# A change to a kernel

A Trainium2 kernel in raw Bass. Each change is traced through the code before it is run; then its result is given, and at the end why.

## The inputs

From the reference program:

~~~python
D_MODEL = 1024
BATCH = 1
SEQ = 512
DEPTH = 1
GLA_HEADS = 4
GLA_DK = 128
GLA_DV = 128
GLA_RANK = 16
GLA_TAU = 16.0
GLA_CHUNK = 64
CONV_CH = D_MODEL // 2
CONV_K = 3
SWA_Q_HEADS = 8
SWA_KV_HEADS = 2
SWA_HEAD_DIM = 64
SWA_WINDOW = 128
D_FF = 2816
FFN_CONV_K = 3
N_BRANCH = 3
EPS = 1e-6
MIX_SIZES = (
    GLA_HEADS * GLA_DK,
    GLA_HEADS * GLA_DK,
    GLA_HEADS * GLA_DV,
    GLA_HEADS * GLA_DV,
    GLA_RANK,
    CONV_CH,
    CONV_CH,
    CONV_CH,
    SWA_Q_HEADS * SWA_HEAD_DIM,
    SWA_KV_HEADS * SWA_HEAD_DIM,
    SWA_KV_HEADS * SWA_HEAD_DIM,
    N_BRANCH * D_MODEL,
)
D_IN_TOTAL = sum(MIX_SIZES)
N_META = 16
D_MIX = 2 * D_MODEL
HG_WIDTH = D_MIX // 2
HG_DK = 128
HG_HEADS = HG_WIDTH // 128
HG_DV = HG_WIDTH // HG_HEADS
HG_KEY = HG_HEADS * HG_DK
HG_CHUNK = 16
M2_WIDTH = D_MIX - HG_WIDTH
M2_HEADDIM = 64
M2_HEADS = M2_WIDTH // M2_HEADDIM
M2_STATE = 128
M2_GROUPS = 2
M2_HPG = M2_HEADS // M2_GROUPS
M2_GN = M2_GROUPS * M2_STATE
M2_CONV = 4
def setup_inputs(seed=0):
    out = dict(first_inputs(seed))
    for name, value in second_inputs(seed + 1).items():
        if name != "x":
            out[name + "_2"] = value
    return out
def setup_inputs(seed=0):
    import zlib
    import numpy as np
    out = dict(_drawn_inputs(seed))
    spreads = {}
    factors = {'gla_b_alpha': 8.0,
     'gla_norm_g': 7.108,
     'swa_sinks': 8.0,
     'g_ffn': 3.373,
     'hg_lb_logits_2': 8.0,
     'hg_norm_w_2': 3.248,
     'm2_conv_b_2': 3.42,
     'm2_d_2': 2.761,
     'ffn_conv_b_2': 4.798}
    for name, (base, spread) in spreads.items():
        noise = np.random.default_rng([zlib.crc32(name.encode()), seed]).standard_normal(out[name].shape)
        drawn = base * np.exp(spread * noise) if base else spread * noise
        out[name] = jnp.asarray(drawn.astype(out[name].dtype))
    for name, factor in factors.items():
        out[name] = (out[name] * factor).astype(out[name].dtype)
    return out
~~~

## The kernel

This version passes the check below. Parts that the changes do not touch are left out, as marked.

~~~python
from contextlib import ExitStack
import numpy as np
import concourse.bass as bass
from concourse import mybir
ALU = mybir.AluOpType
ACT = mybir.ActivationFunctionType
AXX = mybir.AxisListType.X
F32 = mybir.dt.float32
F32R = mybir.dt.float32r
I32 = mybir.dt.int32
P = 128
D = 1024
KD = D // P
SEQ = 512
META = 16
T2 = META + SEQ
BLK = 128
NBLK = SEQ // BLK
BANK = 512
EPS = 1e-6
GLA_H, GLA_C, GLA_RANK, GLA_TAU = 4, 64, 16, 16.0
SWA_G, SWA_T, SWA_HD, SWA_W = 2, 4, 64, 128
CONV_T = 4
FF = 2816
FT = FF // P
# ... lines 26 to 30 left out
USED = META - 2
UNIT = 128
PER = 8
RAW = 3
GA = KD * GLA_RANK
SPL = 3
AHEAD = SPL - 1
MERGE = [(m, br) for m in range(KD) for br in range(2)] + [(m, 2) for m in range(KD)]
# ... lines 39 to 59 left out
def plan():
    groups = []
    def full(kind, n, matrix, col, op="u", k=KD, k0=0, i0=0):
        groups.append((kind, n, [(matrix, k0 + i, col, op, i) for i in range(i0, i0 + k)]))
    o, at = {}, 0
# ... lines 65 to 86 left out
    hq, hf, hi, hg, mz, mx, mb, mc, dt = 0, 1024, 2048, 3072, 4096, 5120, 6144, 6400, 6656
# ... lines 88 to 95 left out
    for kind, t in SSM_ORDER:
# ... lines 97 to 107 left out
GROUPS, FIRST2 = plan()
NG = len(GROUPS)
FIRST_UNIT = [0]
# ... lines 111 to 114 left out
GROUP_OF = {(k, i): n for n, (k, i, _) in enumerate(GROUPS)}
ENDS = sorted({FIRST_UNIT[g + 1] - 1 for g in range(NG)}
              | {min(PER * (s + 1), len(UNITS)) - 1 for s in range(SLABS)})
END_NO = {u: n + 1 for n, u in enumerate(ENDS)}
# ... lines 119 to 123 left out
def slot_of(g):
    return g % SLOTS1 if g < FIRST2 else SLOTS1 + (g - FIRST2 + 1) % SLOTS2
# ... lines 126 to 133 left out
    kind = GROUPS[g][0]
    if g < FIRST2 or kind == "down2":
        return META, T2
    return (USED, T2) if kind in ("oh", "om", "up2", "hg", "mz") else (0, T2)
def base_of(g):
    n = columns(g)[1] - columns(g)[0]
    if g < FIRST2:
        return slot_of(g) * BANK
    first = 2 * BANK * (slot_of(g) - SLOTS1)
    return first if n <= BANK else first + BANK - halves(n)[0][1]
LINE = 64
def halves(n):
    half = 2 * -(-n // 4)
# ... lines 147 to 161 left out
def schedule():
    after = {g: [] for g in range(NG)}
# ... lines 164 to 189 left out
    last = GLA_H + HG_H - 1
# ... lines 191 to 193 left out
        after[g].sort(key=lambda s: s[0] == "prep")
# ... lines 195 to 199 left out
    for kind, which in (("wo", "g_ffn"), ("down", "norm1"), ("om", "norm2"), ("down2", "final")):
        at = [(1, k) if kind == "om" else k for k in range(KD)]
# ... lines 202 to 212 left out
    for where in [("mb", 0), ("mc", 0)] + SSM_ORDER:
# ... lines 214 to 232 left out
        at = after[GROUP_OF[where]]
        if where[0] == "om":
            at[0:0] = pieces
        else:
            early = [x for x in pieces if x[0] == "silu"]
            at[0:0] = early
            at.extend(x for x in pieces if x not in early)
    after[GROUP_OF[("mz", 0)]].append(("square_low", last))
    steps = [("ga_parts", 0)] + [("raw", ("g_mix", k)) for k in range(KD)] + [("slab", 0)]
    steps += [("square", ("g_mix", k)) for k in range(4)] + [("slab", 1)]
    steps += [("square", ("g_mix", k)) for k in range(4, KD)] + [("ga", 0)]
    for g in range(NG):
        if GROUPS[g][:2] == ("gv", 0):
            steps.append(("norm", "g_mix"))
        steps.append(("group", g))
# ... lines 248 to 257 stand in the diff
for _kind, _i in STEPS:
    _new = []
    if _kind == "head_d" and _i < GLA_H:
        _new = [("y", _i)]
    if _kind == "head_v":
        _new = [("v", _i - GLA_H)]
    if _kind == "ssm_v2":
        _new = [("v2", _i)]
    if _kind == "group":
        _k, _j, _ = GROUPS[_i]
        _new = {"cb": [("y", GLA_H + (_j if _k == "cb" else 0))], "y": [("m", _j[0])] if _k == "y" and _j[1] == 2 else [],
                "up": [("a", _j[0])] if _k == "up" and _j[1] else [],
                "up2": [("a2", _j[0])] if _k == "up2" and _j[1] else []}.get(_k, [])
    for _t in _new:
        TILE_NO[_t] = len(TILE_NO) + 1
# ... lines 273 to 278 left out
def program(nc, weights, w_ga, xT, metaT, params, consts, cmask, w_alpha, outT):
    with ExitStack() as ctx:
        def sb(name, shape, dt=F32, scope=ctx):
            return scope.enter_context(nc.sbuf_tensor(name, shape, dt))
        def sem(name):
            return ctx.enter_context(nc.semaphore(name))
        ps = ctx.enter_context(nc.psum_tensor("ps", [P, 8, BANK], F32))
        pf = ps[:].rearrange("p b n -> p (b n)")
        h_res = sb("h_res", [P, KD, T2])
# ... lines 288 to 290 left out
        w_hi = sb("w_hi", [P, SPL, PER * UNIT], F32R)
        w_lo = sb("w_lo", [P, SPL, PER * UNIT], F32R)
        par = sb("par", [P, NPAR])
        cst = sb("cst", [P, CW])
        ones = sb("ones", [P, P])
# ... lines 296 to 299 left out
        r_bc = sb("r_bc", [P, T2])
        gain1 = sb("gain1", [P, KD])
        full = sb("full", [P, 2, T2])
# ... lines 303 to 308 left out
        def pc(name, i=0, rows=P):
            return par[0:rows, PCOL[name] + i:PCOL[name] + i + 1]
        def carve(arena):
            at = [0]
# ... lines 313 to 335 left out
        a_hi = sb("a_hi", [P, FT, SEQ], F32R, s2)
        a_lo = sb("a_lo", [P, FT, SEQ], F32R, s2)
        ffn = sb("ffn", [P, 7, SEQ], F32, s2)
# ... lines 339 to 345 left out
        take, at = carve(arena1[:, :])
# ... lines 347 to 365 left out
        take, at = carve(arena2[:, :])
# ... lines 367 to 387 left out
        dt_t, ac_t, sp = (take(T2, at_=i * T2) for i in (3, 4, 9))
# ... lines 389 to 416 left out
        m_sq = take(2, T2, at_=o2)
        o2 += 2 * T2
        m_st = take(NBLK, P, at_=11 * T2)
        assert max(o2, hg_end) <= N3, (o2, hg_end, N3)
        par_in, cst_in, meta_in, alpha_in = sem("par_in"), sem("cst_in"), sem("meta_in"), sem("alpha_in")
        ga_in, ga_hi_ok, ga_lo_ok, ga_end, ga_ok = (sem("ga_" + x) for x in ("in", "hi", "lo", "end", "ok"))
        gain_in, x_in = sem("gain_in"), [sem(f"x_in{i}") for i in range(KD)]
        w_in = [sem(f"w_in{i}") for i in range(RAW)]
        w_hi_ok, w_lo_ok, unit_end = sem("w_hi_ok"), sem("w_lo_ok"), sem("unit_end")
        acc_free = [sem(f"acc_free{i}") for i in range(SLOTS1 + SLOTS2)]
        dve_chain, act_chain, zeroed = sem("dve_chain"), sem("act_chain"), sem("zeroed")
# ... lines 428 to 433 stand in the diff
        gate2_ok = sem("gate2_ok")
        gain1_ok, gate_ok, up_ok = sem("gain1_ok"), sem("gate_ok"), sem("up_ok")
        out_ok, out_done = sem("out_ok"), sem("out_done")
        tile_lo = sem("tile_lo")
        act_part, silu_ok, f_ok = sem("act_part"), sem("silu_ok"), sem("f_ok")
        negb_ok, lbd_ok, lbe_ok, lb_ok = sem("negb_ok"), sem("lbd_ok"), sem("lbe_ok"), sem("lb_ok")
        pa_ok, sp_ok, cum_ok, exp_ok, ready = (sem(x) for x in ("pa_ok", "sp_ok", "cum_ok", "exp_ok", "ready"))
        sq_hi_ok, sq_lo_ok = sem("head_square_hi"), sem("head_square_lo")
        sc_turned, sc_ok = sem("scores_turned"), sem("scores_ok")
        st_a, st_b, st_c, st_d = sem("st_a"), sem("st_b"), sem("st_c"), sem("st_d")
        attn_ok, tok_ok, state_ok, o_ok, r_ok = (sem(x) for x in ("attn_ok", "tok_ok", "state_ok", "o_ok", "r_ok"))
        sw_s, sw_m, sw_e, sw_p, sw_t, sw_pt, sw_o = (sem(f"swa_{x}") for x in
                                                     ("scores", "max", "exp", "prob", "turned", "probT", "out"))
        sv_t, sv_ok, sw_hi, sw_lo = sem("sv_turned"), sem("sv_ok"), sem("swa_hi"), sem("swa_lo")
        ssm_sem = {x: sem("ssm_" + x) for x in
# ... lines 449 to 451 left out
        def acc(g, rows=P):
            c0, c1 = columns(g)
            return pf[0:rows, base_of(g):base_of(g) + c1 - c0]
        def product_done(eng, g):
            eng.wait_ge(unit_end, group_end(g))
        def evacuated(eng, g):
            eng.wait_ge(acc_free[slot_of(g)], TURN[g] + 1)
        def sums(which):
            c0, c1 = norm_columns(which)
            first = 7 * BANK if c1 - c0 <= BANK else 7 * BANK - halves(c1 - c0)[0][1]
            return first, c1 - c0
        def residual_ready(eng, which, k):
            if which == "g_mix":
                eng.wait_ge(x_in[k], 16)
            elif which == "norm2":
                evacuated(eng, GROUP_OF[("om", (1, k))])
            else:
                evacuated(eng, GROUP_OF[({"g_ffn": "wo", "norm1": "down", "final": "down2"}[which], k)])
        def square_parts(n):
            if n < GLA_H:
                return g_osq, y_hi[:, n, :], y_lo[:, n, :]
            return h_osq[:, USED:], v_hi[:, n - GLA_H, :], v_lo[:, n - GLA_H, :]
        def main(v):
# ... lines 475 to 480 stand in the diff
            sp.dma_start(par[:, 0:KD], params[:, 0:KD]).then_inc(gain_in, 16)
            sp.dma_start(w_raw[:, RAW - 1, 0:GA], w_ga).then_inc(ga_in, 16)
            for k in range(KD):
                sp.dma_start(h_res[:, k, META:T2], x_v[:, k, :]).then_inc(x_in[k], 16)
            for s in range(SLABS):
                if s >= RAW:
                    sp.wait_ge(w_lo_ok, s - RAW + 1)
                if s == RAW - 1:
                    sp.wait_ge(ga_lo_ok, 1)
                n = min(PER, len(UNITS) - PER * s) * UNIT
                sp.dma_start(w_raw[:, s % RAW, 0:n], weights[s, :, 0:n]).then_inc(w_in[s % RAW], 16)
                if s == 0:
                    sp.dma_start(par[:, KD:], params[:, KD:]).then_inc(par_in, 16)
                if s == 2:
                    sp.dma_start(cst[:, :], consts[:, 0:CW]).then_inc(cst_in, 16)
                    sp.dma_start(seg64, consts[:, CW:CW + SEQ]).then_inc(cst_in, 16)
# ... lines 497 to 511 stand in the diff
                if t % 4 == 0:
                    return
                pool.wait_ge(ssm_sem["sq"], t + 1)
                if t % 4 > 1:
                    pool.wait_ge(ssm_sem["added"], 3 * (t // 4) + t % 4 - 1)
# ... lines 517 to 526 stand in the diff
            last_tiles()
        @block.tensor
        def _(pe):
            def mm(out, lhsT, rhs, start=True, stop=True):
                return nc.tensor.matmul(out, lhsT, rhs, start=start, stop=stop)
            def turn(out, x):
                k = x.shape[0]
                return nc.tensor.transpose(out, x, ident[0:k, 0:k])
            def group(g):
                kind, idx, units = GROUPS[g]
                c0, c1 = columns(g)
                if TURN[g]:
                    evacuated(pe, [k for k in range(g) if slot_of(k) == slot_of(g)][-1])
# ... lines 540 to 546 left out
                for n, (_, _, _, op, i) in enumerate(units):
# ... lines 548 to 551 left out
                    if n == 0 or u % PER == 0:
                        pe.wait_ge(w_lo_ok, s + 1)
                    if op == "u":
                        which = "g_mix" if g < GROUP_OF[("up", (0, 0))] else "g_ffn" if g < FIRST2 else (
                            "norm2" if kind == "up2" else "norm1")
                        hi, lo = u_hi[:, i, u_columns(which, c0, c1)], u_lo[:, i, u_columns(which, c0, c1)]
                        pe.wait_ge(u_lo_ok, KD * NORMS.index(which) + i + 1)
                    elif op[0] == "y":
                        hi, lo = y_hi[:, 4 * int(op[1]) + i, :], y_lo[:, 4 * int(op[1]) + i, :]
                        if op == "y2":
                            pe.wait_ge(sw_lo, SWA_G * NBLK)
                        else:
                            pe.wait_ge(tile_lo, TILE_NO[("y", 4 * int(op[1]) + i)])
                    elif op == "m":
                        hi, lo = m_hi[:, i, :], m_lo[:, i, :]
                        pe.wait_ge(tile_lo, TILE_NO[("m", i)])
                    elif op == "a":
                        hi, lo = a_hi[:, i, :], a_lo[:, i, :]
                        pe.wait_ge(tile_lo, TILE_NO[("a" if kind == "down" else "a2", i)])
                    else:
                        hi, lo = v_hi[:, i, c0 - USED:c1 - USED], v_lo[:, i, c0 - USED:c1 - USED]
                        pe.wait_ge(tile_lo, TILE_NO[("v" if kind == "oh" else "v2", i)])
                    wh, wl = w_hi[:, s % SPL, w:w + rows], w_lo[:, s % SPL, w:w + rows]
# ... lines 575 to 579 left out
                    if u in END_NO:
                        last.then_inc(unit_end, 1)
            def ga(_):
                pe.wait_ge(ga_lo_ok, 1)
                wh, wl = w_hi[:, SPL - 1, :], w_lo[:, SPL - 1, :]
                for k in range(KD):
                    at = u_columns("g_mix", META, T2)
                    hi, lo = u_hi[:, k, at], u_lo[:, k, at]
                    cols = slice(GLA_RANK * k, GLA_RANK * (k + 1))
                    pe.wait_ge(u_lo_ok, k + 1)
                    for j, (wt, x) in enumerate(((wh, hi), (wl, hi), (wh, lo))):
                        last = mm(ps[0:GLA_RANK, 6, :], wt[:, cols], x, start=(k == 0 and j == 0),
                                  stop=(k == KD - 1 and j == 2))
                last.then_inc(ga_end, 1)
# ... lines 594 to 605 stand in the diff
                if which == "norm1":
                    pe.wait_ge(meta_sum, 1)
                    mm(ps[:, 5, 0:META], ones[:, :], ffn[:, 4, 0:META])
                    mm(ps[:, 6, :], ones[:, :], r_bc[:, 0:SEQ])
                    pe.wait_ge(scaled_sum, 1)
                    mm(ps[:, 7, :], ones[:, :], ffn[:, 0, :]).then_inc(sum_ok, 1)
                    return
                for a, b in halves(n):
                    last = mm(pf[:, first + a:first + b], ones[:, :], r_bc[:, a:b])
                last.then_inc(sum_ok, 1)
            def prep(n):
                if n < GLA_H:
# ... lines 618 to 622 left out
                    mm(ps[:, 7, :], wal[0:GLA_RANK, n * P:(n + 1) * P], ga_sb[0:GLA_RANK, :]).then_inc(pa_ok, 1)
            def head_a(n):
# ... lines 625 to 633 left out
                for b in range(NBLK):
                    at = b * BLK
# ... lines 636 to 682 left out
            def head_d(n):
                gla = n < GLA_H
                pe.wait_ge(sq_lo_ok, n + 1)
                _, hi, lo = square_parts(n)
# ... lines 687 to 699 left out
            def swa_a(n):
# ... lines 701 to 708 left out
                for i in range(2):
                    for g in range(SWA_G):
                        lo = slice(SWA_HD * g, SWA_HD * (g + 1))
# ... lines 712 to 725 left out
            def swa_c(n):
# ... lines 727 to 730 left out
                for i in range(2):
                    js = range(1 if b == 0 else 0, 2)
                    at = (2 * th + i) * BLK
                    for j in js:
                        for g in range(SWA_G):
                            lo = slice(SWA_HD * g, SWA_HD * (g + 1))
# ... lines 737 to 749 left out
            def ssm_bc(g):
# ... lines 751 to 761 left out
                mm(ps[0:META, 7, 128:144], m_bc[g][:, 0:META], m_bc[2 + g][:, 0:META]).then_inc(S["bct"], 1)
# ... lines 763 to 791 left out
            def ssm_c(t):
# ... lines 793 to 795 left out
                for b in range(NBLK):
                    out = [ps[rows, 4, b * P:(b + 1) * P] for rows in side]
                    for i, rows in enumerate(side):
                        mm(out[i], m_xt[:, 0, b, rows], m_at[:, i, b, :], stop=False)
                    for i, rows in enumerate(side):
                        mm(out[i], m_st[:, b, rows], m_er[:, i, META + b * BLK:META + (b + 1) * BLK], start=False)
                for i, rows in enumerate(side):
                    last = mm(ps[rows, 7, 288:304], m_xtm[0:META, 0, rows], m_atm[0:META, i, :])
                last.then_inc(S["C"], 1)
            def ssm_sum(g):
                pe.wait_ge(S["added"], 3 * (g + 1))
                pe.wait_ge(S["attn"], 5 if g == 0 else M2_T)
                pe.wait_ge(S["state"], 5 if g == 0 else M2_T)
                mm(ps[:, 5, :], ones[:, :], m_sq[:, g, META:T2])
# ... lines 810 to 822 stand in the diff
            chain = [0]
            table = [None]
            def f(out, in_, func, **k):
                if func in (ACT.Tanh, ACT.Sigmoid, ACT.Silu):
                    table[0] = func
                return nc.scalar.activation(out, in_, func, **k)
            def exp_ln():
                if table[0] != "exp_ln":
                    nc.scalar.preload_act_table_set("natural_log_exp_and_others")
                    table[0] = "exp_ln"
            def link(ins):
                chain[0] += 1
                ins.then_inc(act_chain, 1)
                act.wait_ge(act_chain, chain[0])
            split = [0]
            def split_weights(g):
                split_until(min(SLABS, (FIRST_UNIT[g + 1] - 1) // PER + AHEAD + 1))
            def split_until(until):
                for s in range(split[0], until):
# ... lines 842 to 845 left out
                    if s >= SPL:
                        act.wait_ge(unit_end, slab_end(s - SPL))
                    f(w_hi[:, s % SPL, 0:n], w_raw[:, s % RAW, 0:n], ACT.Copy).then_inc(w_hi_ok, 1)
                split[0] = max(split[0], until)
            def group(g):
                split_weights(g)
                kind, i, _ = GROUPS[g]
                if kind in ("gr", "hg"):
                    if kind == "gr" and i:
                        act.wait_ge(tile_lo, TILE_NO[("y", GLA_H + i - 1)])
# ... lines 856 to 859 left out
                    f(c_a if kind == "gr" else h_thg[:, USED:], gate, ACT.Tanh, scale=0.5).then_inc(act_part, 1)
                elif kind == "hf":
                    evacuated(act, g)
                    f(f2[i % 2], f2[i % 2], ACT.Tanh, scale=0.5).then_inc(act_part, 1)
                elif kind == "hq":
# ... lines 865 to 867 left out
                    f(h_thq, q2[i % 2], ACT.Tanh, scale=0.5).then_inc(act_part, 1)
                elif kind == "gate" and i[1] != 1:
                    gate_tanh(g)
                elif kind in ("up", "up2"):
                    j, half = i
                    c = FT * half + j
                    a = "a" if kind == "up" else "a2"
                    if half:
                        act.wait_ge(up_ok, j + 1 + (0 if kind == "up" else FT))
                        f(ffn[:, 4 + j % 2, :], ffn[:, (j % 2) * 2, :], ACT.Silu).then_inc(silu_ok, 1)
                    dst = ffn[:, (j % 2) * 2 + half, :]
                    if j >= 2:
                        act.wait_ge(tile_lo, TILE_NO[(a, j - 2)])
                    evacuated(act, g)
                    x = full[:, g % 2, 0:columns(g)[1] - columns(g)[0]]
                    if kind == "up":
                        f(dst, x, ACT.Identity, scale=pc("fconv", 3 * c + 2)).then_inc(act_part, 1)
                    else:
                        f(dst, x[:, META - USED:], ACT.Identity, scale=pc("fconv2", 3 * c + 2),
                          bias=pc("fconvb2", c)).then_inc(act_part, 1)
                elif kind == "dt":
# ... lines 889 to 895 left out
                    f(sp[0:M2_R, :], sp[0:M2_R, :], ACT.Ln, bias=ones[0:M2_R, 0:1]).then_inc(ssm_sem["dt"], 1)
                elif kind == "mz":
# ... lines 898 to 900 left out
                    f(full[:, i % 2, USED:], m_z[i % 2][:, USED:], ACT.Tanh, scale=0.5).then_inc(act_part, 1)
# ... lines 902 to 904 left out
            def gate_tanh(g):
                gate = mrg[:, KD + MERGE.index(GROUPS[g][1]) % 2, :]
                evacuated(act, g)
                f(gate, gate, ACT.Tanh, scale=0.5).then_inc(gate_ok, 1)
# ... lines 909 to 914 left out
            def ga_parts(_):
                exp_ln()
                act.wait_ge(ga_in, 16)
                f(w_hi[:, SPL - 1, 0:GA], w_raw[:, RAW - 1, 0:GA], ACT.Copy).then_inc(ga_hi_ok, 1)
            def raw(which_k):
# ... lines 920 to 922 left out
                if (which, k) == ("norm1", 0):
                    act.wait_ge(gain1_ok, 1)
                residual_ready(act, which, k)
                c0, c1 = norm_columns(which)
                f(u_hi[:, k, u_columns(which, c0, c1)], h_res[:, k, c0:c1], ACT.Identity, scale=gain_of(which, k)).then_inc(u_hi_ok, 1)
            def raw_meta(_):
                act.wait_ge(meta_in, 16)
                for k in range(KD):
                    last = f(u_hi[:, k, 0:META], h_res[:, k, 0:META], ACT.Identity, scale=pc("norm1", k))
                last.then_inc(meta_hi_ok, 1)
            def root(out, x, n):
                link(f(out, x, ACT.Ln, scale=1.0 / n, bias=pc("eps")))
# ... lines 935 to 940 stand in the diff
                n = c1 - c0
                out = full[:, k % 2, 0:n] if k else r_bc[:, 0:n]
                if which == "norm2" and k:
                    act.wait_ge(tile_lo, TILE_NO[("v2", M2_T - 1)])
                    out = m_y[:, k, 0:n]
# ... lines 946 to 952 stand in the diff
                        act.wait_ge(sq2_added, k - 2)
                    f(ffn[:, 1 + k % 2 if k else 0, :], h_res[:, k, c0:c1], ACT.Square, scale=pc("g_final", k))\
                        .then_inc(sq2_ok, 1)
                    if k == 0:
                        act.wait_ge(meta_in, 16)
# ... lines 958 to 969 stand in the diff
                act.wait_ge(sum_ok, i + 1)
                if which == "norm1":
                    f(r_bc[:, 0:META], ps[:, 5, 0:META], ACT.Ln, scale=1.0 / D, bias=pc("eps"))
# ... lines 973 to 984 stand in the diff
            def prep(n):
                if n >= GLA_H:
                    split_weights(GROUP_OF[("hg", n - GLA_H)] + 1)
                else:
                    exp_ln()
                    act.wait_ge(pa_ok, n + 1)
                    if n == 0:
                        act.wait_ge(negb_ok, 1)
                    x = ps[:, 7, :]
                    link(f(gt1, x, ACT.Abs, bias=pc("b_alpha", n)))
                    link(f(gt1, gt1, ACT.Exp, scale=-1.0))
                    f(gt1, gt1, ACT.Ln, bias=ones[:, 0:1])
                    f(gt2, x, ACT.Relu, scale=-1.0, bias=negb[:, n:n + 1]).then_inc(sp_ok, 1)
# ... lines 998 to 1003 left out
                    f(gcum, gcum, ACT.Exp, scale=-s).then_inc(exp_ok, 1)
            def prep_ln(n):
                exp_ln()
                act.wait_ge(f_ok, n - GLA_H + 1)
                f(lf2, f2[n % 2], ACT.Ln).then_inc(sp_ok, 1)
            def prep_exp(n):
# ... lines 1010 to 1014 left out
                f(h_mid, h_mid, ACT.Exp).then_inc(exp_ok, 1)
# ... lines 1016 to 1029 left out
            def head_c(n):
                gla = n < GLA_H
                act.wait_ge(st_c, n + 1)
                if n:
                    act.wait_ge(tile_lo, TILE_NO[("y", n - 1) if n <= GLA_H else ("v", n - 1 - GLA_H)])
# ... lines 1035 to 1044 left out
                x, hi, _ = square_parts(n)
                f(hi, x, ACT.Copy).then_inc(sq_hi_ok, 1)
# ... lines 1047 to 1059 left out
            def swa_a(n):
# ... lines 1061 to 1069 left out
                f(s_small[:, 4, :], s_small[:, 2, :], ACT.Exp).then_inc(sw_e, 1)
# ... lines 1071 to 1083 left out
            def ssm_bc(g):
                act.wait_ge(S["bct"], g + 1)
                if g == 0:
                    act.wait_ge(tile_lo, TILE_NO[("v", HG_H - 1)])
# ... lines 1088 to 1090 left out
            def ssm_a(t):
                act.wait_ge(S["A"], t + 1)
                for i in range(2):
# ... lines 1094 to 1097 left out
                    last = f(m_atm[0:META, i, :], ps[0:META, 7, 16 * i:16 * i + 16], ACT.Relu, scale=-1.0,
                             bias=m_colm[0:META, 0, 2 * t + i:2 * t + i + 1])
# ... lines 1100 to 1104 left out
                f(m_dtm[0:META, :], m_dtm[0:META, :], ACT.Exp).then_inc(S["exp"], 1)
                for i in range(2):
                    h = 2 * t + i
                    for b in range(NBLK):
                        last = f(m_at[:, i, b, :], ps[:, 4 + i, b * BLK:(b + 1) * BLK], ACT.Relu, scale=-1.0,
                                 bias=m_cols[:, 0, b, h:h + 1])
                link(last)
                f(m_atm[0:META], m_atm[0:META], ACT.Exp, scale=-1.0)
                f(m_at, m_at, ACT.Exp, scale=-1.0).then_inc(S["decay"], 1)
            def ssm_sq(t):
                act.wait_ge(S["gated"], t + 1)
                out = m_z[t % 2] if t % 4 else m_sq[:, t // 4, :]
                f(out[:, USED:], m_y[:, t, USED:], ACT.Square).then_inc(S["sq"], 1)
                if t == M2_T - 1:
                    exp_ln()
            def ssm_v2(t):
                product_done(act, GROUP_OF[("oh", KD - 1)])
                act.wait_ge(S["gated"], t + 1)
                f(v_hi[:, t, :], m_y[:, t, USED:], ACT.Identity, scale=pc("m2norm", t)).then_inc(S["v2hi"], 1)
            def ssm_sum(g):
                exp_ln()
                act.wait_ge(S["sum"], g + 1)
# ... lines 1127 to 1129 left out
                f(r[:, USED:], r[:, USED:], ACT.Exp, scale=-0.5).then_inc(S["r"], 1)
            stages = {"ga_parts": ga_parts, "raw": raw, "raw_meta": raw_meta, "slab": lambda s: split_until(s + 1), "square": square, "norm": norm, "bounds": bounds, "group": group_and_slab, "prep": prep, "prep_ln": prep_ln, "prep_exp": prep_exp, "slab_behind": slab_behind, "gate_tanh": gate_tanh, "head_a": head_a, "head_b": head_b, "head_c": head_c,
# ... lines 1132 to 1139 left out
        def _(dve):
# ... lines 1141 to 1143 left out
            def link(ins):
                chain[0] += 1
                ins.then_inc(dve_chain, 1)
                dve.wait_ge(dve_chain, chain[0])
            def tt(out, a, b, op):
                return V.tensor_tensor(out, a, b, op)
# ... lines 1150 to 1155 left out
            def scaled(out, x, s, r):
                return V.scalar_tensor_tensor(out=out, in0=x, scalar=s, in1=r, op0=ALU.mult, op1=ALU.mult)
            def twice_silu(out, th, x):
                return V.scalar_tensor_tensor(out=out, in0=th, scalar=1.0, in1=x, op0=ALU.add, op1=ALU.mult)
            def parts(hi, lo, x):
                link(V.tensor_copy(hi, x))
                tt(lo, x, hi, ALU.subtract).then_inc(tile_lo, 1)
            low = [0]
            def low_weights(g):
                low_until(min(SLABS, (FIRST_UNIT[g + 1] - 1) // PER + AHEAD + 1))
            def low_until(until):
                for s in range(low[0], until):
                    n = min(PER, len(UNITS) - PER * s) * UNIT
                    dve.wait_ge(w_hi_ok, s + 1)
                    tt(w_lo[:, s % SPL, 0:n], w_raw[:, s % RAW, 0:n], w_hi[:, s % SPL, 0:n], ALU.subtract)\
                        .then_inc(w_lo_ok, 1)
                low[0] = max(low[0], until)
            def ga_parts(_):
                link(V.memset(ones[:, :], 1.0))
                V.tensor_copy(ones_r[:, :], ones[:, 0:1]).then_inc(zeroed, 1)
# ... lines 1176 to 1179 left out
            def finish_up():
# ... lines 1181 to 1188 left out
                if kind == "up":
                    link(madd(dst[:, 1:], x[:, 0:SEQ - 1], pc("fconv", 3 * c + 1), dst[:, 1:]))
                    last = madd(dst[:, 2:], x[:, 0:SEQ - 2], pc("fconv", 3 * c), dst[:, 2:])
                else:
                    o = META - USED
                    link(madd(dst, x[:, o - 1:o - 1 + SEQ], pc("fconv2", 3 * c + 1), dst))
                    last = madd(dst, x[:, o - 2:o - 2 + SEQ], pc("fconv2", 3 * c), dst)
                if not half:
                    last.then_inc(up_ok, 1)
                    return
                link(last)
                dve.wait_ge(silu_ok, j + 1 + (0 if kind == "up" else FT + M2_T + 2 * M2_G))
                link(mul(ffn[:, 6, :], ffn[:, 4 + j % 2, :], dst))
# ... lines 1202 to 1207 stand in the diff
                    low_weights(g)
                free = acc_free[slot_of(g)]
                x = acc(g)
                n = columns(g)[1] - columns(g)[0]
                r = r_bc[:, USED:T2] if kind in ("hg", "mz") else r_bc[:, 0:n]
                product_done(dve, g)
                if g in ROOT_AT:
                    dve.wait_ge(rstd_ok, NORMS.index(ROOT_AT[g]) + 1)
                if g == 0:
                    mul(ga_sb[0:GLA_RANK, :], ps[0:GLA_RANK, 6, :], r[0:GLA_RANK, :]).then_inc(ga_ok, 1)
                if kind == "gq":
                    if i:
                        dve.wait_ge(st_a, i)
                    scaled(qf1, x, float(P) ** -0.5, r).then_inc(free, 1)
                elif kind == "gk":
                    mul(kf1, x, r).then_inc(free, 1)
                elif kind in ("gv", "hi"):
                    if i:
                        dve.wait_ge(st_a, i if kind == "gv" else GLA_H + i)
                    mul(vf1 if kind == "gv" else vf2, x, r).then_inc(free, 1)
# ... lines 1228 to 1239 left out
                elif kind == "sq":
                    scaled(s_q[:, i, :], x, float(SWA_HD) ** -0.5, r).then_inc(free, 1)
# ... lines 1242 to 1246 left out
                elif kind == "gate":
                    mul(mrg[:, KD + MERGE.index(i) % 2, :], x, r).then_inc(free, 1)
# ... lines 1249 to 1261 left out
                elif kind == "y":
                    m, br = i
                    dve.wait_ge(gate_ok, MERGE.index(i) + 1)
                    gate, part, more = mrg[:, KD + MERGE.index(i) % 2, :], mrg[:, m, :], mrg[:, KD + 2, :]
                    twice_silu(more if br else part, gate, x).then_inc(free, 1)
# ... lines 1267 to 1278 left out
                elif kind in ("down", "oh", "down2"):
                    c0, c1 = columns(g)
                    tile = h_res[:, i, c0:c1]
                    tt(tile, x, tile, ALU.add).then_inc(free, 1)
                elif kind in ("up", "up2"):
                    mul(full[:, g % 2, 0:n], x, r).then_inc(free, 1)
                    pending[0] = g
                elif kind == "dt":
                    rows = slice(0, M2_R)
                    mul(sp[rows, :], x[rows, :], r[rows, :]).then_inc(free, 1)
# ... lines 1289 to 1302 left out
            def om_add(i):
# ... lines 1304 to 1309 left out
                tt(tile, tile, om_r[:, c0:c1], ALU.add).then_inc(acc_free[slot_of(g)], 1)
            def hf_fin(i):
                dve.wait_ge(act_part, PART_NO[GROUP_OF[("hf", i)]])
                link(V.tensor_scalar(f2[i % 2], f2[i % 2], lb1[:, i:i + 1], lb[:, i:i + 1], ALU.mult, ALU.add))
                V.tensor_scalar(k2, f2[i % 2], -1.0, 1.0, ALU.mult, ALU.add).then_inc(f_ok, 1)
            def conv_tile(kind, i):
                return {"mb": m_bc[i % 2], "mc": m_bc[2 + i % 2], "mx": m_x[:, i % 2, :]}[kind]
            def conv1(which):
# ... lines 1318 to 1321 left out
                madd(dst[:, 3:], x[:, 0:T2 - 3], pc("m2conv", 4 * c), dst[:, 3:]).then_inc(S["conv"], 1)
# ... lines 1323 to 1325 left out
            def raw(which_k):
# ... lines 1327 to 1332 left out
                at = u_columns(which, c0, c1)
                V.scalar_tensor_tensor(out=u_lo[:, k, at], in0=h_res[:, k, c0:c1], scalar=gain_of(which, k),
                                       in1=u_hi[:, k, at], op0=ALU.mult, op1=ALU.subtract).then_inc(u_lo_ok, 1)
# ... lines 1336 to 1342 left out
            def square(which_k):
# ... lines 1344 to 1347 left out
                if k and which != "norm2" and (which, k) != ("final", KD - 1):
                    dve.wait_ge(sq_ok, KD * i + k + 1)
                    tt(r_bc[:, 0:n], r_bc[:, 0:n], full[:, k % 2, 0:n], ALU.add).then_inc(sq_added, 1)
                if which == "norm1" and k:
                    dve.wait_ge(sq2_ok, k + 1)
                    tt(ffn[:, 0, :], ffn[:, 0, :], ffn[:, 1 + k % 2, :], ALU.add).then_inc(sq2_added, 1)
                if which == "norm1" and k == 0:
                    dve.wait_ge(meta_sq, 1)
                    V.tensor_reduce(ffn[:, 4, 0:META], ffn[:, 3, 0:KD * META].rearrange("p (k t) -> p t k", t=META),
                                    AXX, ALU.add).then_inc(meta_sum, 1)
                if which == "norm1" and k == KD - 1:
                    dve.wait_ge(sq_added, (KD - 1) * (i + 1))
                    dve.wait_ge(sq2_added, KD - 1)
                    madd(ffn[:, 0, :], r_bc[:, 0:n], EPS, ffn[:, 0, :]).then_inc(scaled_sum, 1)
            def add_squares(which):
                i = NORMS.index(which)
                c0, c1 = norm_columns(which)
                total = r_bc[:, 0:c1 - c0]
                for k in range(1, KD):
                    dve.wait_ge(sq_ok, KD * i + k + 1)
                    tt(total, total, m_y[:, k, 0:c1 - c0], ALU.add).then_inc(sq_added, 1)
# ... lines 1369 to 1378 stand in the diff
                    taps = slice(PCOL["m2conv"], PCOL["m2convb"] + 12)
                    V.tensor_scalar(par[:, taps], par[:, taps], 0.5, None, ALU.mult)
                    mul(gain1[:, :], par[:, PCOL["g_final"]:PCOL["g_final"] + KD],
                        par[:, PCOL["norm1"]:PCOL["norm1"] + KD]).then_inc(gain1_ok, 1)
                    V.tensor_scalar(negb, par[:, PCOL["b_alpha"]:PCOL["b_alpha"] + GLA_H], -1.0, None, ALU.mult)\
                        .then_inc(negb_ok, 1)
            def bounds(_):
                a, b = PCOL["lb0"], PCOL["lb1"]
                tt(lb, par[:, b:b + HG_H], par[:, a:a + HG_H], ALU.subtract).then_inc(lbd_ok, 1)
                dve.wait_ge(lbe_ok, 1)
                link(V.tensor_scalar(lb, lb, 1.0, None, ALU.add))
                link(V.reciprocal(lb, lb))
                link(V.tensor_scalar(lb1, lb, -0.5, 0.5, ALU.mult, ALU.add))
                tt(lb, lb, lb1, ALU.add).then_inc(lb_ok, 1)
# ... lines 1393 to 1405 left out
            def prep(n):
                if n < GLA_H:
                    dve.wait_ge(act_part, PART_NO[GROUP_OF[("gr", n)]])
# ... lines 1409 to 1419 left out
                    tt(e[2], cum, bc(cum[:, :, GLA_C - 1], GLA_C), ALU.subtract).then_inc(cum_ok, 1)
# ... lines 1421 to 1439 left out
                dve.wait_ge(act_part, PART_NO[GROUP_OF[("hq", i)]])
# ... lines 1441 to 1470 left out
                dve.wait_ge(act_part, PART_NO[GROUP_OF[("hg", i)]])
                gate = h_gate[:, i % 2, USED:]
                twice_silu(gate, h_thg[:, USED:], gate).then_inc(gate2_ok, 1)
            def prep_sum(n):
# ... lines 1475 to 1478 left out
                tt(whole[:, :, 0:HG_S], whole[:, :, 0:HG_S], bc(h_mid, HG_S), ALU.subtract).then_inc(cum_ok, 1)
# ... lines 1480 to 1488 left out
            def head_b(n):
# ... lines 1490 to 1496 left out
                first = 1 if gla else 0
# ... lines 1498 to 1505 left out
            def square_low(n):
                dve.wait_ge(sq_hi_ok, n + 1)
                x, hi, lo = square_parts(n)
                tt(lo, x, hi, ALU.subtract).then_inc(sq_lo_ok, 1)
            def head_v(n):
# ... lines 1511 to 1515 left out
                hi, lo = (y_hi[:, i, :], y_lo[:, i, :]) if gla else (v_hi[:, i, :], v_lo[:, i, :])
# ... lines 1517 to 1520 left out
            def swa_a(n):
# ... lines 1522 to 1534 left out
                tt(pairs(s_small[:, 2, :]), sink, pairs(s_small[:, 0, :]), ALU.subtract).then_inc(sw_m, 1)
# ... lines 1536 to 1539 left out
            def swa_c(n):
# ... lines 1541 to 1544 left out
                hi = y_hi[:, to, b * BLK:(b + 1) * BLK]
                link(V.tensor_copy(hi, x))
                tt(y_lo[:, to, b * BLK:(b + 1) * BLK], x, hi, ALU.subtract).then_inc(sw_lo, 1)
            def ssm_dt(_):
# ... lines 1549 to 1551 left out
                V.scalar_tensor_tensor(out=ac_st[0:M2_R, :], in0=ac_hi[0:M2_R, :], scalar=minus_low, in1=ac_t[0:M2_R, :],
                                       op0=ALU.mult, op1=ALU.add).then_inc(S["stack"], 1)
# ... lines 1554 to 1618 left out
            stages = {"ga_parts": ga_parts, "raw": raw, "raw_meta": raw_meta, "slab": lambda s: low_until(s + 1), "square": square, "add_squares": add_squares, "norm": norm, "bounds": bounds, "second_start": second_start, "group": group, "prep": prep, "prep_sum": prep_sum, "head_a": head_a, "head_b": head_b,
# ... lines 1620 to 1651 left out
    for u, (name, k, col, _, _) in enumerate(UNITS):
# ... lines 1653 to 1692 left out
    out = nc.dram_tensor("outT", (D, SEQ), F32, kind="ExternalOutput").ap()
# ... lines 1694 to 1696 left out
~~~

## The check

Each version is built for the chip and then run in the instruction-level simulator with its race detector on. The run must end, and the outputs must be finite and agree with the reference within bounds. A version can fail by a data race, a semaphore race, a deadlock, NaN or inf, wrong values, a read of memory that it has not written, or a refusal by the build. The simulator fills memory that was never written with NaN and refuses most reads of bytes that still belong to an earlier tile. The race detector takes semaphore waits and drains, with what follows from them, as order. Queue order serves between TensorE's matmuls and transposes, except in the row-tile case below; on another engine it does not order a compute instruction's write after an earlier compute instruction's read, whatever the distance. It also counts as data races, when nothing orders them, two engines on one PSUM bank and 32-partition quadrant, reads included; two matmuls from different row tiles of one tiling mode into one bank and quadrant; and two Pool instructions in which different Q7 cores both read or both write the same 16 partitions, the cores being counted from each operand's start partition. A wait on an engine's compute instruction covers its earlier compute instructions. Most reads of SBUF or PSUM bytes last written under another tensor's name are refused, padding included.

## Change 1, to the kernel above

~~~diff
--- before.py
+++ after.py
@@ -248,10 +248,11 @@
         steps.extend(after[g])
     return steps
 STEPS = schedule()
+LAST_PARTS = (slice(0, SEQ // 2), slice(SEQ // 2, SEQ))
+POOL_TILES = 3
 NORMS = ["g_mix", "g_ffn", "norm1", "norm2", "final"]
 SUMS_AT = {GROUP_OF[("gv", 0)]: ("g_mix", 0), GROUP_OF[("up", (0, 0))]: ("g_ffn", 5),
-           GROUP_OF[("hf", 0)]: ("norm1", 6), GROUP_OF[("up2", (0, 1))]: ("norm2", 3),
-           GROUP_OF[("down2", KD - 1)]: ("seven", 12)}
+           GROUP_OF[("hf", 0)]: ("norm1", 6), GROUP_OF[("up2", (0, 1))]: ("norm2", 3)}
 ROOT_AT = {0: "g_mix", GROUP_OF[("up", (0, 0))]: "g_ffn", GROUP_OF[("hf", 0)]: "norm1",
            GROUP_OF[("up2", (0, 0))]: "norm2"}
 TILE_NO = {}
@@ -428,6 +429,7 @@
         sq_ok, sq_added, sum_ok, rstd_ok = sem("sq_ok"), sem("sq_added"), sem("sum_ok"), sem("rstd_ok")
         sq2_ok, sq2_added, meta_sq, meta_sum = sem("sq2_ok"), sem("sq2_added"), sem("meta_sq"), sem("meta_sum")
         first_rstd, scaled_sum = sem("first_rstd"), sem("scaled_sum")
+        half_end, last_ok, last_sq, last_sum, last_rstd = (sem("last_" + x) for x in ("half", "tile", "square", "sum", "root"))
         final_g, final_r, out2_ok = sem("final_gained"), sem("final_root"), sem("out2_ok")
         u_hi_ok, u_lo_ok = sem("u_hi_ok"), sem("u_lo_ok")
         meta_hi_ok, meta_lo_ok = sem("meta_hi_ok"), sem("meta_lo_ok")
@@ -475,6 +477,7 @@
             return v[:, META:T2].rearrange("p (b t) -> p b t", t=BLK)
         def gain_of(which, k):
             return gain1[:, k:k + 1] if which == "norm1" else pc(which, k)
+        out_v = outT.rearrange("(k p) t -> p k t", p=P)
         @block.sync
         def _(sp):
             x_v = xT.rearrange("(k p) t -> p k t", p=P)
@@ -497,15 +500,12 @@
                     sp.dma_start(msk[:, :], cmask).then_inc(cst_in, 16)
                     sp.dma_start(wal[0:GLA_RANK, :], w_alpha).then_inc(alpha_in, 16)
                     sp.dma_start(h_res[:, :, 0:META], metaT.rearrange("(k p) t -> p k t", p=P)).then_inc(meta_in, 16)
-            out_v = outT.rearrange("(k p) t -> p k t", p=P)
-            for k in (2, 3, 4, 0, 5, 6, 1, 7):
-                if k < 2:
-                    sp.wait_ge(out2_ok, k + 1)
-                    sp.dma_start(out_v[:, k, :], ffn[:, k, :]).then_inc(out_done, 16)
-                else:
-                    sp.wait_ge(out_ok, k - 1)
-                    sp.dma_start(out_v[:, k, :], h_res[:, k, META:T2]).then_inc(out_done, 16)
-            sp.wait_ge(out_done, 16 * KD)
+            n = KD - POOL_TILES
+            for part, c in enumerate(LAST_PARTS):
+                for k0, k1 in ((3, 5), (5, 7), (7, 8)):
+                    sp.wait_ge(out_ok, n * part + k1 - POOL_TILES)
+                    sp.dma_start(out_v[:, k0:k1, c], h_res[:, k0:k1, META + c.start:META + c.stop]).then_inc(out_done, 16)
+            sp.wait_ge(out_done, 16 * 10)
         @block.gpsimd
         def _(pool):
             def ssm_sq(t):
@@ -517,10 +517,11 @@
                 total = m_sq[:, t // 4, USED:]
                 nc.gpsimd.tensor_tensor(total, total, m_z[t % 2][:, USED:], ALU.add).then_inc(ssm_sem["added"], 1)
             def last_tiles():
-                pool.wait_ge(final_g, 2)
-                pool.wait_ge(final_r, 1)
-                for k in range(2):
-                    nc.gpsimd.tensor_tensor(ffn[:, k, :], ffn[:, k, :], r_bc[:, 0:SEQ], ALU.mult).then_inc(out2_ok, 1)
+                pool.wait_ge(final_g, POOL_TILES)
+                for part, c in enumerate(LAST_PARTS):
+                    pool.wait_ge(final_r, part + 1)
+                    for k in range(POOL_TILES):
+                        nc.gpsimd.tensor_tensor(ffn[:, k, c], ffn[:, k, c], r_bc[:, c], ALU.mult).then_inc(out2_ok, 1)
             for kind, i in STEPS:
                 if kind == "ssm_sq":
                     ssm_sq(i)
@@ -594,12 +595,35 @@
             def seven_squares():
                 pe.wait_ge(sq_added, (KD - 1) * NORMS.index("final") + KD - 2)
                 mm(ps[:, 7, :], ones[:, :], r_bc[:, 0:SEQ], stop=False)
-            def last_square():
-                pe.wait_ge(sq_ok, KD * len(NORMS))
-                mm(ps[:, 7, :], ones[:, :], full[:, (KD - 1) % 2, 0:SEQ], start=False).then_inc(sum_ok, 1)
+            def last_square(part):
+                pe.wait_ge(last_sq, part + 1)
+                c = LAST_PARTS[part]
+                mm(ps[:, 7, c], ones[:, :], full[:, (KD - 1) % 2, c], start=False).then_inc(last_sum, 1)
+            def last_group(_):
+                g = NG - 1
+                units = GROUPS[g][2]
+                evacuated(pe, [k for k in range(g) if slot_of(k) == slot_of(g)][-1])
+                out = acc(g)
+                for part, c in enumerate(LAST_PARTS):
+                    for n, (_, _, _, _, i) in enumerate(units):
+                        u = FIRST_UNIT[g] + n
+                        s, w = u // PER, UNIT * (u % PER)
+                        if part == 0 and n == 12:
+                            seven_squares()
+                        if part == 1 and n == 6:
+                            last_square(0)
+                        if n == 0 or u % PER == 0:
+                            pe.wait_ge(w_lo_ok, s + 1)
+                        hi, lo = a_hi[:, i, c], a_lo[:, i, c]
+                        pe.wait_ge(tile_lo, TILE_NO[("a2", i)])
+                        wh, wl = w_hi[:, s % SPL, w:w + P], w_lo[:, s % SPL, w:w + P]
+                        for j, (wt, x) in enumerate(((wh, hi), (wl, hi), (wh, lo))):
+                            last = mm(out[:, c], wt, x, start=(n == 0 and j == 0), stop=(n == len(units) - 1 and j == 2))
+                        if part and u in END_NO:
+                            last.then_inc(unit_end, 1)
+                    if part == 0:
+                        last.then_inc(half_end, 1)
             def norm(which):
-                if which == "seven":
-                    return seven_squares()
                 first, n = sums(which)
                 pe.wait_ge(zeroed, 1)
                 pe.wait_ge(sq_added, (KD - 1) * (NORMS.index(which) + 1))
@@ -810,13 +834,15 @@
                 mm(ps[:, 6, 384:386], ones[:, :], m_sq[:, g, USED:META]).then_inc(S["sum"], 1)
             def last_norm(which):
                 if which == "final":
-                    last_square()
+                    last_square(1)
             stages = {"norm": last_norm, "ga": ga, "group": group, "prep": prep, "head_a": head_a, "head_b": head_b,
                       "head_c": head_c, "head_d": head_d, "swa_v": lambda _: swa_v(), "swa_a": swa_a,
                       "swa_b": swa_b, "swa_c": swa_c, "ssm_dt": lambda _: ssm_dt(), "ssm_bc": ssm_bc,
                       "ssm_a": ssm_a, "ssm_b": ssm_b, "ssm_c": ssm_c, "ssm_sum": ssm_sum}
             for kind, i in STEPS:
-                if kind in stages:
+                if (kind, i) == ("group", NG - 1):
+                    last_group(i)
+                elif kind in stages:
                     stages[kind](i)
         @block.scalar
         def _(act):
@@ -935,6 +961,10 @@
                 return f(out, out, ACT.Exp, scale=-0.5)
             def square(which_k):
                 which, k = which_k
+                if which == "final" and k == 0:
+                    exp_ln()
+                if which == "final" and k == KD - 1:
+                    return
                 i = NORMS.index(which)
                 residual_ready(act, which, k)
                 c0, c1 = norm_columns(which)
@@ -946,7 +976,7 @@
                 elif k >= 3:
                     act.wait_ge(sq_added, (KD - 1) * i + k - 2)
                 f(out, h_res[:, k, c0:c1], ACT.Square).then_inc(sq_ok, 1)
-                if which == "final" and k < 2:
+                if which == "final" and k < POOL_TILES:
                     f(ffn[:, k, :], h_res[:, k, META:T2], ACT.Identity, scale=pc("final", k)).then_inc(final_g, 1)
                 if which == "norm1":
                     if k >= 3:
@@ -958,12 +988,13 @@
                         f(ffn[:, 3, 0:KD * META].rearrange("p (k t) -> p k t", t=META), h_res[:, :, 0:META],
                           ACT.Square).then_inc(meta_sq, 1)
             def norm(which):
+                if which == "final":
+                    return last_norm()
                 i = NORMS.index(which)
                 c0, c1 = norm_columns(which)
                 first, n = sums(which)
-                if which != "final":
-                    split_weights({"g_mix": GROUP_OF[("gv", 0)], "g_ffn": GROUP_OF[("up", (0, 0))],
-                                   "norm1": FIRST2, "norm2": GROUP_OF[("up2", (0, 0))]}[which])
+                split_weights({"g_mix": GROUP_OF[("gv", 0)], "g_ffn": GROUP_OF[("up", (0, 0))],
+                               "norm1": FIRST2, "norm2": GROUP_OF[("up2", (0, 0))]}[which])
                 exp_ln()
                 if which == "g_mix":
                     act.wait_ge(par_in, 16)
@@ -973,12 +1004,22 @@
                     link(f(r_bc[:, META:T2], ps[:, 7, :], ACT.Ln, scale=1.0 / D, bias=pc("eps2")))
                     f(r_bc[:, :], r_bc[:, :], ACT.Exp, scale=-0.5).then_inc(rstd_ok, 1)
                     root(e2[:, 3, META:T2], ps[:, 6, :], D).then_inc(first_rstd, 1)
-                elif which == "final":
-                    link(f(r_bc[:, 0:n], ps[:, 7, :], ACT.Ln, scale=1.0 / D, bias=pc("eps")))
-                    f(ps[:, 6, :], r_bc[:, 0:n], ACT.Exp, scale=-0.5).then_inc(rstd_ok, 1)
-                    f(r_bc[:, 0:n], r_bc[:, 0:n], ACT.Exp, scale=-0.5).then_inc(final_r, 1)
                 else:
                     root(r_bc[:, 0:n], pf[:, first:first + n], D).then_inc(rstd_ok, 1)
+            def last_norm():
+                act.wait_ge(sq_added, (KD - 1) * NORMS.index("final") + KD - 3)
+                for part, c in enumerate(LAST_PARTS):
+                    tile = h_res[:, KD - 1, META + c.start:META + c.stop]
+                    act.wait_ge(last_ok, part + 1)
+                    f(full[:, (KD - 1) % 2, c], tile, ACT.Square).then_inc(last_sq, 1)
+                    act.wait_ge(last_sum, part + 1)
+                    link(f(r_bc[:, c], ps[:, 7, c], ACT.Ln, scale=1.0 / D, bias=pc("eps")))
+                    f(ps[:, 6, c], r_bc[:, c], ACT.Exp, scale=-0.5).then_inc(last_rstd, 1)
+                    f(r_bc[:, c], r_bc[:, c], ACT.Exp, scale=-0.5).then_inc(final_r, 1)
+                for part, c in enumerate(LAST_PARTS):
+                    for k0, k1 in ((0, 2), (2, POOL_TILES)):
+                        act.wait_ge(out2_ok, POOL_TILES * part + k1)
+                        nc.scalar.dma_start(out_v[:, k0:k1, c], ffn[:, k0:k1, c]).then_inc(out_done, 16)
             def bounds(_):
                 act.wait_ge(lbd_ok, 1)
                 f(lb, lb, ACT.Exp).then_inc(lbe_ok, 1)
@@ -1202,6 +1243,8 @@
                 parts(a_hi[:, j, :], a_lo[:, j, :], ffn[:, 6, :])
             def group(g):
                 finish_up()
+                if g == NG - 1:
+                    return low_weights(g)
                 kind, i, units = GROUPS[g]
                 late = kind == "om" or (kind, i) in (("mz", 4), ("mz", 7))
                 if not late:
@@ -1369,10 +1412,16 @@
                     dve.wait_ge(sq_added, (KD - 1) * i + k)
             def norm(which):
                 if which == "final":
-                    dve.wait_ge(rstd_ok, NORMS.index(which) + 1)
-                    for k in range(2, KD):
-                        scaled(h_res[:, k, META:T2], h_res[:, k, META:T2], pc(which, k), ps[:, 6, :])\
-                            .then_inc(out_ok, 1)
+                    for part, c in enumerate(LAST_PARTS):
+                        at = slice(META + c.start, META + c.stop)
+                        if part == 0:
+                            dve.wait_ge(half_end, 1)
+                        else:
+                            product_done(dve, NG - 1)
+                        tt(h_res[:, KD - 1, at], acc(NG - 1)[:, c], h_res[:, KD - 1, at], ALU.add).then_inc(last_ok, 1)
+                        dve.wait_ge(last_rstd, part + 1)
+                        for k in range(POOL_TILES, KD):
+                            scaled(h_res[:, k, at], h_res[:, k, at], pc(which, k), ps[:, 6, c]).then_inc(out_ok, 1)
                 if which == "g_mix":
                     dve.wait_ge(par_in, 16)
                     V.memset(g_attn, 0.0)
~~~

### Trace

1. The diff, in order.
- Constants: `LAST_PARTS` cuts 512 columns into 0:256 and 256:512; `POOL_TILES = 3`; the "seven" entry leaves `SUMS_AT`.
- Semaphores: five new ones, `half_end, last_ok, last_sq, last_sum, last_rstd`. `out_v` moves outward.
- Sync: output DMAs of `h_res` tiles 3 to 7 in six pieces, then `out_done` at 160.
- Pool: three `ffn` tiles, in two halves.
- PE: `last_square(part)` on bank 7; `last_group` runs the last down2 group half by half.
- ACT: `square` for final 7 returns; `last_norm` writes `full`, `r_bc` and bank 6, then issues four DMAs.
- DVE: `group(NG-1)` only splits weights; the final norm adds tile 7 and scales by halves.

2. Output counts. `out_ok` rises 5 times per part, so sync waits for 2, 4, 5, then 7, 9, 10, matching tiles 3-4, 5-6 and 7. `out2_ok` rises 3 times per part and ACT waits for 2, 3, 5, 6. Sync issues 6 DMAs and ACT issues 4, so `out_done` reaches 160 and the only wait asks for 160. The counts agree, and waiting for the full total leaves no ambiguity between the increments.

3. Weight slabs. Could `last_group` need a slab that has been replaced before part 1? It has 22 units, passed twice, and `unit_end` rises only in part 1. The remaining groups come in tile counts whose units sum to multiples of 8 by the printed sizes (8 per input tile, 8 groups of 4 or 22 per output matrix), though parts of `plan` are left out. With a total that is a multiple of 8, the group starts at offset 2 of slab q-2 and ends in slab q, which is three slabs, and `SPL = 3` holds them. ACT's split of slab q waits for the end of q-3, which lies in an earlier group. PE therefore finds all three slabs in both passes, with no cycle.

4. Bank 7. `seven_squares` at n = 12 of part 0 waits `sq_added` ≥ 28 + 6 = 34 and writes all 512 columns with start. `last_square(0)` adds onto columns 0:256 with `start=False`, and its bits are set. ACT reads the half after `last_sum` ≥ 1 with a linked Ln. PE writes bank 7 again only after `last_sq` ≥ 2, which ACT issues after that link. Both directions are ordered.

5. `full` slot 1 and `r_bc`. Slot 1 was last used by square 5, and its add is number 33. ACT waits 28 + 5 = 33 before writing. ACT's overwrite of `r_bc` comes after `last_sum`, which follows PE's read in `seven_squares`. Pool reads each half after `final_r` ≥ part + 1, and the other half is disjoint. These close.

6. Bank 6. ACT writes 0:256, and DVE reads it after `last_rstd` ≥ 1 in five `scaled` instructions. ACT's second write needs `last_sum` 2, hence `last_sq` 2, hence `last_ok` 2. The DVE add that gives `last_ok` 2 follows the five scaled reads, and a wait on it covers them. DVE's read of part 1 waits `last_rstd` ≥ 2. No two engines meet there.

7. Extra Pool tile. `ffn[:, 2, :]` was an up2 buffer. ACT writes it in final square 2 after `residual_ready`, so after down2 tile 2 was evacuated by DVE, later than all DVE work on up2. Pool waits `final_g` ≥ 3. Pool touches only SBUF. This is in order.

8. The accumulator of the last group. `columns` gives META to T2 for down2, n = 512, so `base_of` returns `2 * BANK * (slot_of(g) - SLOTS1)`, aligned to a bank. Both `out[:, 0:256]` and `out[:, 256:512]` thus lie in the same 2 KiB bank, over all 128 partitions. A clear of written bits by the start matmul of part 1 reaches the whole bank, but part 0 is already complete and its data stays, so the values survive.

9. Who touches that bank between the halves? At the end of part 0 PE does `last.then_inc(half_end, 1)`. DVE does `dve.wait_ge(half_end, 1)` and then `tt(..., acc(NG - 1)[:, c], ...)`, which reads columns 0:256. PE goes directly on to part 1, with n = 0 writing columns 256:512 of the bank.

10. Is there a wait on PE that keeps it off until DVE has read? For n = 0 to 5 the waits are `w_lo_ok` for slabs already split and `tile_lo` for a2 tiles already finished in part 0. Neither depends on the DVE add. The first wait that does is at n = 6: `last_square(0)` waits `last_sq` ≥ 1, which ACT gives after `last_ok` ≥ 1. By then 6 × 3 = 18 matmuls of part 1 have been issued, unordered with the DVE read.

11. Do disjoint columns save it? The Trainium skill's page "PSUM — Partial Sum Buffer" states that a TensorE write and a VectorE read on one bank and quadrant collide even when the columns are disjoint, and that guarding must be per bank and quadrant. The check counts the same pair as a data race. All four quadrants are shared here. The suspicion stands.

12. The second half. DVE's add there waits `product_done(dve, NG - 1)`, after PE's last matmul in the bank, so only the first half is exposed. `acc_free` of the last group is no longer raised; its printed reader, ACT's square of tile 7, returns before the wait. Lines 1344-1347 of DVE's square are left out.

13. Progress. PE at n = 6 needs ACT's square, which needs DVE's add, which needs only `half_end`. No cycle appears.

14. Weighing. Slabs, counts, banks 6 and 7 and `r_bc` hold. The read of columns 0:256 by DVE beside 18 unordered PE writes into the same bank is present on every schedule, so the race detector is expected to report it first.

Verdict before the run: it fails with a data race (chance of passing: 4 in 100).

### Result

The version failed with a data race.

~~~text
PsumBankConflict: PSUM bank conflict (core 0): DVE READ(ps) and the earlier PE WRITE(ps) both use PSUM bank 2, partitions 0-31, and nothing orders them: the earlier instruction is PE instruction #10404 and engine DVE is only synchronized with PE instructions through #10386.
Prior Instruction I-14150 :  PE Matmult out=[dt.float32@ps_set+1280:[[4096, 128], [1, 256]]] in=[dt.float32r@a_lo_set+2816:[[11264, 128], [1, 256]], dt.float32r@w_hi_set+896:[[3072, 128], [1, 128]]] start_tensor_calc=False stop_tensor_calc=False tile_size=(128, 128) tile_position=(0, 0)  update:S[unit_end]++1
Current Instruction I-20999 : DVE TensorTensor wait:S[last_half]>=1 out=[dt.float32@h_res_set+3712:[[4224, 128], [1, 256]]] in=[dt.float32@ps_set+1024:[[4096, 128], [1, 256]], dt.float32@h_res_set+3712:[[4224, 128], [1, 256]]] op=AluOpType.add  update:S[last_tile]++1
~~~

## Trying a fix

Steps 8 to 11 found this fault. `ps_set+1024` is the DVE read of bank 2, columns 0:256; `ps_set+1280` is the PE write of columns 256:512. `#10404` against `#10386` is step 10's 6 × 3 = 18 matmuls. The repair gives each half its own bank, keeping the overlap that a PE wait would end.

~~~diff
--- before.py
+++ after.py
@@ -455,4 +455,7 @@
             c0, c1 = columns(g)
             return pf[0:rows, base_of(g):base_of(g) + c1 - c0]
+        def last_acc(part):
+            first = base_of(NG - 1) + part * BANK
+            return pf[:, first:first + SEQ // 2]
         def product_done(eng, g):
             eng.wait_ge(unit_end, group_end(g))
@@ -604,6 +607,6 @@
                 units = GROUPS[g][2]
                 evacuated(pe, [k for k in range(g) if slot_of(k) == slot_of(g)][-1])
-                out = acc(g)
                 for part, c in enumerate(LAST_PARTS):
+                    out = last_acc(part)
                     for n, (_, _, _, _, i) in enumerate(units):
                         u = FIRST_UNIT[g] + n
@@ -619,5 +622,5 @@
                         wh, wl = w_hi[:, s % SPL, w:w + P], w_lo[:, s % SPL, w:w + P]
                         for j, (wt, x) in enumerate(((wh, hi), (wl, hi), (wh, lo))):
-                            last = mm(out[:, c], wt, x, start=(n == 0 and j == 0), stop=(n == len(units) - 1 and j == 2))
+                            last = mm(out, wt, x, start=(n == 0 and j == 0), stop=(n == len(units) - 1 and j == 2))
                         if part and u in END_NO:
                             last.then_inc(unit_end, 1)
@@ -1419,5 +1422,5 @@
                         else:
                             product_done(dve, NG - 1)
-                        tt(h_res[:, KD - 1, at], acc(NG - 1)[:, c], h_res[:, KD - 1, at], ALU.add).then_inc(last_ok, 1)
+                        tt(h_res[:, KD - 1, at], last_acc(part), h_res[:, KD - 1, at], ALU.add).then_inc(last_ok, 1)
                         dve.wait_ge(last_rstd, part + 1)
                         for k in range(POOL_TILES, KD):
~~~

Part 0 stays in bank 2 and part 1 goes to bank 3, the second bank of the same slot, which `base_of` gives to wide groups. The last group's `evacuated` wait follows the DVE reads of the wide `up2` groups, so bank 3 should be free. Each half starts its own accumulation and both engines use `last_acc`. No count changes. The risks are a user of bank 3 in left-out lines and a later fault that the first hid. Chance of passing: 87 in 100.

The patched version stopped with an error in the simulator.

~~~text
RuntimeError: I-14220: start=False matmul into ps outside an open accumulation group in that PSUM bank (none started, already stopped, or the data belongs to another group): missing start=True?
~~~

### A second try, on top of the first

The bank conflict is gone and a fault that it hid shows. From I-14150, PE's matmul at part 1, n = 5, count `last_square(0)` as 2 instructions, 16 units of 4 as 64, and 2 `w_lo_ok` waits. That makes 68, so after one wait I-14220 is, by this count, the matmul of `last_square(1)`. `seven_squares` opens one group over bank 7 with `stop=False`; `last_square(0)` takes the default `stop=True` and closes it, so the second `start=False` finds none open. The change's split of `last_square` set this off. Each half needs its own group. Moving only the stop to part 1 would make ACT read an open group. Banks 7 and 5, one per half, keep the early sum and let each close before its read.

~~~diff
--- before.py
+++ after.py
@@ -598,9 +598,10 @@
             def seven_squares():
                 pe.wait_ge(sq_added, (KD - 1) * NORMS.index("final") + KD - 2)
-                mm(ps[:, 7, :], ones[:, :], r_bc[:, 0:SEQ], stop=False)
+                for part, c in enumerate(LAST_PARTS):
+                    mm(ps[:, 7 - 2 * part, c], ones[:, :], r_bc[:, c], stop=False)
             def last_square(part):
                 pe.wait_ge(last_sq, part + 1)
                 c = LAST_PARTS[part]
-                mm(ps[:, 7, c], ones[:, :], full[:, (KD - 1) % 2, c], start=False).then_inc(last_sum, 1)
+                mm(ps[:, 7 - 2 * part, c], ones[:, :], full[:, (KD - 1) % 2, c], start=False).then_inc(last_sum, 1)
             def last_group(_):
                 g = NG - 1
@@ -1017,5 +1018,5 @@
                     f(full[:, (KD - 1) % 2, c], tile, ACT.Square).then_inc(last_sq, 1)
                     act.wait_ge(last_sum, part + 1)
-                    link(f(r_bc[:, c], ps[:, 7, c], ACT.Ln, scale=1.0 / D, bias=pc("eps")))
+                    link(f(r_bc[:, c], ps[:, 7 - 2 * part, c], ACT.Ln, scale=1.0 / D, bias=pc("eps")))
                     f(ps[:, 6, c], r_bc[:, c], ACT.Exp, scale=-0.5).then_inc(last_rstd, 1)
                     f(r_bc[:, c], r_bc[:, c], ACT.Exp, scale=-0.5).then_inc(final_r, 1)
~~~

Each half now has one start, one stop and a read after its stop. Bank 5 lies outside the accumulator slots, since the SSM stages use it beside them. Its earlier ACT and DVE accesses precede the squares and adds behind `sq_added` 34, for which PE waits before writing. Both `r_bc` halves are read before `last_sum` 1. Counts stay unchanged. What remains is a left-out user of bank 5 or a further hidden fault in the final norm. Chance of passing: 86 in 100.

The patched version passed the check.

The pass confirms the bank split for the accumulator and, with it, one accumulation group per half for the square sums, though the patched version was not run on a chip. It cures the bank conflict, adds no wait and gives up no overlap of the change; it takes banks 3 and 5 as well. That bank 5 lies outside the accumulator slots rested on the left-out `SLOTS2`; the pass supports it. No printed place needs the same mend.

## Why change 1 failed

Two engines on one PSUM bank and quadrant need an order between them even at disjoint columns; the check's text states this. Before the change DVE's add waited `product_done`, so it came after every matmul of the last group.

The second fault has another rule: for matmuls issued as this kernel issues them, the simulator takes a `start=False` matmul only into a bank whose accumulation group is open, and a stop closes the group over all columns of the bank, on the quadrants that it wrote. Groups on different quadrants are apart: in `ssm_c`, which passes, the first of two `out[i]` in bank 4 is stopped before the second takes its `start=False` matmul (`side`, which gives their rows, is left out).

By the Trainium skill's page "PSUM — Partial Sum Buffer", a chip raises `PSUM_COLLISION` for the first fault and the read can return wrong data if the accesses overlap in time, so harm is likely (not run). For the second the same page says that the last-matmul flag has no observable effect on hardware, so the sum would likely have been right there; the second try is thus needed for the simulator's rule, and likely mends nothing that a chip would meet.

The trace in hindsight. Steps 9 to 11 decided the first fault, and they hold. Step 3's offset 2 rested on the left-out `plan`. The first message supports it: w_hi+896 is unit position 7 of slot 0 at i = 5, so the group begins at position 2, and the `unit_end` update there marks a slab end. Step 8's aligned base is settled by ps+1024.

Step 4 is right about the written bits and the waits, but it did not ask whether the group was still open. The run after the first try stopped on just that, by the count at the matmul of `last_square(1)`. Step 12's doubt about left-out DVE lines is answered only by the patched version's pass, which also bears out bank 6, the counts and step 13's progress.

To carry over. When a group's columns are split so that one engine reads the first part while TensorE writes the second, check that the parts lie in different PSUM banks or that TensorE waits for the read before it writes the second part; to see which matmuls are exposed, count those TensorE issues before its first wait that depends on the read. Check too, for matmuls issued as this kernel issues them, that no part takes a `start=False` matmul after a stop on another part of the same bank and quadrant, unless that part's own new start, with `stop=False`, comes between.
